# A change to a kernel

A Trainium2 kernel in raw Bass. Each change is traced through the code before it is run; then its result is given, and at the end why.

## The inputs

From the reference program:

~~~python
D_MODEL = 2048
BATCH = 1
SEQ = 256
DEPTH = 2
N_MIXERS = 2
N_GLA_LAYERS = (DEPTH + 1) // 2
N_FOX_LAYERS = DEPTH // 2
GLA_HEADS = 4
GLA_KEY_DIM = D_MODEL // 2
GLA_VAL_DIM = D_MODEL
GLA_HEAD_K = GLA_KEY_DIM // GLA_HEADS
GLA_HEAD_V = GLA_VAL_DIM // GLA_HEADS
GLA_GATE_RANK = 16
GLA_GATE_TEMP = 16.0
GLA_CHUNK = 64
GLA_IN = 2 * GLA_KEY_DIM + 2 * GLA_VAL_DIM + GLA_GATE_RANK
FOX_HEAD_DIM = 128
FOX_HEADS = D_MODEL // FOX_HEAD_DIM
FOX_BLOCK = 128
FOX_IN = 4 * D_MODEL + FOX_HEADS
D_FF = ((8 * D_MODEL + 2) // 3 + 255) // 256 * 256
RMS_EPS = 1e-6
kernel_name = "hybrid_gla_fox_interleaved"
_drawn_inputs = setup_inputs
def setup_inputs(seed: int = 0) -> dict:
    key = jax.random.key(seed)
    ks = jax.random.split(key, 17)
    f32 = jnp.float32
    def nrm(k, shape, scale):
        return jax.random.normal(k, shape, f32) * scale
    D = D_MODEL
    return {
        "x": nrm(ks[0], (BATCH, SEQ, D), 1.0),
        "norm_mix": 1.0 + nrm(ks[1], (DEPTH, D), 0.02),
        "norm_ffn": 1.0 + nrm(ks[2], (DEPTH, D), 0.02),
        "gla_w_in": nrm(ks[3], (N_GLA_LAYERS, D, GLA_IN), D ** -0.5),
        "gla_w_g2": nrm(ks[4], (N_GLA_LAYERS, GLA_GATE_RANK, GLA_KEY_DIM), GLA_GATE_RANK ** -0.5),
        "gla_b_g2": nrm(ks[5], (N_GLA_LAYERS, GLA_KEY_DIM), 0.02),
        "gla_o_gain": 1.0 + nrm(ks[6], (N_GLA_LAYERS, GLA_HEAD_V), 0.02),
        "gla_w_o": nrm(ks[7], (N_GLA_LAYERS, GLA_VAL_DIM, D), GLA_VAL_DIM ** -0.5),
        "fox_w_in": nrm(ks[8], (N_FOX_LAYERS, D, FOX_IN), D ** -0.5),
        "fox_b_f": 1.0 + nrm(ks[9], (N_FOX_LAYERS, FOX_HEADS), 0.1),
        "fox_q_gain": 1.0 + nrm(ks[10], (N_FOX_LAYERS, FOX_HEAD_DIM), 0.02),
        "fox_k_gain": 1.0 + nrm(ks[11], (N_FOX_LAYERS, FOX_HEAD_DIM), 0.02),
        "fox_w_o": nrm(ks[12], (N_FOX_LAYERS, D, D), D ** -0.5),
        "ffn_w_gate": nrm(ks[13], (DEPTH, D, D_FF), D ** -0.5),
        "ffn_w_up": nrm(ks[14], (DEPTH, D, D_FF), D ** -0.5),
        "ffn_w_down": nrm(ks[15], (DEPTH, D_FF, D), D_FF ** -0.5),
    }
def setup_inputs(seed=0):
    import zlib
    import numpy as np
    out = dict(_drawn_inputs(seed))
    spreads = {}
    factors = {'norm_ffn': 3.019,
     'gla_b_g2': 8.0,
     'gla_o_gain': 4.389,
     'fox_b_f': 36.2,
     'fox_q_gain': 32.992,
     'fox_k_gain': 34.592}
    for name, (base, spread) in spreads.items():
        noise = np.random.default_rng([zlib.crc32(name.encode()), seed]).standard_normal(out[name].shape)
        drawn = base * np.exp(spread * noise) if base else spread * noise
        out[name] = __import__('jax').numpy.asarray(drawn.astype(out[name].dtype))
    for name, factor in factors.items():
        out[name] = (out[name] * factor).astype(out[name].dtype)
    return out
~~~

## The kernel

This version passes the check below. Parts that the changes do not touch are left out, as marked.

~~~python
from contextlib import ExitStack
import numpy as np
import concourse.bass as bass
from concourse import mybir
F32 = mybir.dt.float32
F32R = mybir.dt.float32r
U32 = mybir.dt.uint32
ALU = mybir.AluOpType
ACT = mybir.ActivationFunctionType
AX = mybir.AxisListType
P = 128
Q = 32
SLOTS = 4
KC_CHUNK = 2
N = 512
TB = 2
# ... lines 17 to 19 left out
class Lin:
    def __init__(self, base, per=0, reg=None):
        self.base, self.per, self.reg = base, per, reg
    def __add__(self, k):
        return Lin(self.base + k, self.per, self.reg)
    def __mul__(self, k):
        return Lin(self.base * k, self.per * k, self.reg)
    def rounds(self):
        assert self.per % SLOTS == 0
        return Lin(self.base // SLOTS, self.per // SLOTS, self.reg)
    @property
    def v(self):
        return self.base if self.reg is None else self.reg * self.per + self.base
def wait(eng, sem, count):
    if count.reg is not None or count.base > 0:
        eng.wait_ge(sem, count.v)
def build(nc, x, norm_mix, norm_ffn, gla_w_in, gla_w_g2, gla_b_g2, gla_o_gain, gla_w_o,
          fox_w_in, fox_b_f, fox_q_gain, fox_k_gain, fox_w_o, w_gate, w_up, w_down, out):
    S, D = x.shape[1], x.shape[2]
    KC = D // P
    DT = D // N
    CH = KC // KC_CHUNK
    DFF = w_gate.shape[2]
    FT = DFF // N
    HC = DFF // P
# ... lines 45 to 49 left out
    GH = D // HV
# ... lines 51 to 53 left out
    QT = KD // N
# ... lines 55 to 63 left out
    G = {}
# ... lines 65 to 67 left out
        G[name] = g
        g += tiles
    SEVEN = 4
# ... lines 71 to 79 left out
    GU0, GU1 = 3, FT - 1
    GU = GU1 - GU0
    ORDER_GU = [("one", 0, j) for j in range(1, 7)] + [("seven", 0, 0), ("seven", 1, 0), ("one", 0, 7)]         + [("one", 1, j) for j in range(1, CH)]
    def down_step(layer, pp, j):
        return layer * (GU + DT // 2 * SEVEN) + GU + pp * SEVEN + j
    def gate_step(layer, i):
        base = layer * (GU + DT // 2 * SEVEN) - GU0
        return Lin(base + i) if isinstance(i, int) else Lin(base, 1, i)
# ... lines 88 to 93 stand in the diff
    DONE = LAST0 + 5
    C_GV = C["gla_in"] + 2 * QT * CH
    C_FV = C["fox_in"] + 2 * DT * CH
    ctx = ExitStack()
    with ctx:
        def sb(name, shape, dt=F32):
            return ctx.enter_context(nc.sbuf_tensor(name, shape, dt))
        def sem(name):
            return ctx.enter_context(nc.semaphore(name))
# ... lines 103 to 114 left out
        stage = sb("stage", [P, TB, N])
# ... lines 116 to 138 left out
        base = -(-nc.sbuf_base // 512) * 512
        room = [0]
        def at(name, shape, offset, dt=F32):
            size = 4 * int(np.prod(shape[1:]))
            room[0] = max(room[0], offset + size)
            return nc.alloc_sbuf_tensor_at(name, shape, dt, offset=base + offset)
        K = 1024
        ht_hi = at("ht_hi", [P, HC, S], 0, F32R)
        ht_lo = at("ht_lo", [P, HC, S], 44 * K, F32R)
        hraw = at("ht_raw", [P, N // P, S], 88 * K)
# ... lines 149 to 172 left out
        ac = at("gla_ac", [P, GH, P], 86 * K)
# ... lines 174 to 179 left out
        fwn = at("fox_wn", [P, NCOLS], 64 * K)
        fwn_hl = at("fox_wn_hl", [P, NCOLS], 68 * K, F32R)
        fz = at("fox_z", [FH, 5, S], 72 * K)
        psums = at("fox_sums", [P, 2, FH], 91 * K)
        prec = at("fox_rec", [P, 2, FH], 91 * K + 128)
        pmax = at("fox_max", [P, 2, 2], 91 * K + 256)
        assert base + room[0] <= nc.sbuf_usable_end, (base, room[0], nc.sbuf_usable_end)
        def over(name, shape, address, dt=F32):
            return nc.alloc_sbuf_tensor_at(name, shape, dt, offset=address)
# ... lines 189 to 194 stand in the diff
        xs_hi, xs_lo = (at(f"x_sum_{i}", [P, 4, P], (34 + 44 * (i == "lo")) * K, F32R) for i in ("hi", "lo"))
        xs_raw = at("x_sum_raw", [P, 4, P], 78 * K)
        d_hi = over("diff_hi", [P, 4, N], xt_at + xt_half, F32R)
        d_lo = over("diff_lo", [P, 4, N], xt_at + 3 * xt_half, F32R)
        d_raw = over("diff_raw", [P, 4, N], xt_at + 3 * xt_half)
# ... lines 200 to 202 left out
        tp = ctx.enter_context(nc.psum_tensor("tp", [P, 4, S], F32))
        wk = ctx.enter_context(nc.psum_tensor("wk", [P, 2, N], F32))
# ... lines 205 to 216 left out
        staged, turned, tp_hi, tp_lo = sem("staged"), sem("turned"), sem("tp_hi_read"), sem("tp_lo_read")
# ... lines 218 to 240 left out
                                                            sem("prob_turned"), sem("prob_T_done"))
        neg_made = sem("causal_mask_made")
        fv_done, og_done, pv_mm, rec_done = sem("fox_v_done"), sem("og_done"), sem("pv_product"), sem("rec_done")
        sum_raw, sum_hi, sum_lo = sem("sums_made"), sem("sums_high"), sem("sums_low")
        diff_raw, diff_hi, diff_lo, diff_used = (sem("differences_made"), sem("differences_high"),
# ... lines 246 to 251 stand in the diff
        seven_acc = [tp[:, 2 * i:2 * i + 2, :].rearrange("p a t -> p (a t)") for i in range(2)]             + [wk[:, i, :] for i in range(2)]
        block = ctx.enter_context(nc.Block())
        GAIN_MIX0, GAIN_MIX1, GAIN_FFN0, GAIN_FFN1, GAIN_O, BIAS_G, GAIN_QK = 0, 16, 32, 48, 64, 68, 76
        ROW_LOADS = 5
        @block.sync
        def _(sp):
            def load(src, row, col, c, j):
                slot = j % SLOTS
                wait(sp, lo_done, c + (j - SLOTS + 1))
                sp.dma_start(
                    raw[:, slot, :].rearrange("p (k n) -> p k n", n=N),
                    src[row:row + KC_CHUNK * P, bass.ds(col, N) if not isinstance(col, int) else slice(col, col + N)]
                    .rearrange("(k p) n -> p k n", p=P)).then_inc(landed[slot], 16)
            def project(src, col0, tiles, c0):
                with sp.Fori(0, tiles // 2) as i:
                    for j in range(2 * CH):
# ... lines 268 to 280 stand in the diff
                    .then_inc(x_landed[h], 16)
            x_before = {0: (0,), 1: (1,), 2: (2,), 3: (3,), 4: (4, 5), 5: (6,), 6: (7,)}
            for j in range(2 * CH):
                for h in x_before.get(j, ()):
                    load_x(h)
                load(gla_w_in[0], j % CH * KC_CHUNK * P, j // CH * N, Lin(C["gla_in"]), j)
# ... lines 287 to 293 left out
            for b in range(TB):
                sp.wait_ge(staged, G["ffn1"] + FT + DT + b)
                sp.dma_start(out[0, b * P:(b + 1) * P, (DT - 1) * N:DT * N], stage[:, b, :]).then_inc(last_stored, 16)
            sp.wait_ge(last_stored, 16 * TB)
        @block.tensor
        def _(pe):
            def turn(n, second=ident):
                wait(pe, tp_hi, n)
                wait(pe, tp_lo, n)
                wait(pe, staged, n + 1)
# ... lines 304 to 307 left out
                last.then_inc(turned, 1)
            def tile(pair, c, off, hi, lo, chunks=CH, turn_n=None, mid=None, before=None, ready=None,
                     rows_first=False, second=ident):
                for j in range(chunks):
                    if before is not None:
                        before(j)
                    if ready is not None and j == chunks - 2:
                        pe.wait_ge(tp_hi, ready)
                        pe.wait_ge(tp_lo, ready)
                    if j == 4:
                        if turn_n is not None:
                            turn(turn_n, second)
                        if mid is not None:
                            mid()
                    if j == 6 and turn_n is not None:
                        wait(pe, tp_hi, turn_n + 1)
                        wait(pe, tp_lo, turn_n + 1)
                    slot = (c.base + off + j) % SLOTS
                    wait(pe, lo_done, c + (off + j + 1))
                    order = [(r, b) for r in range(KC_CHUNK) for b in range(TB)]
                    if rows_first and j == chunks - 1:
                        order = [(r, b) for b in range(TB) for r in range(KC_CHUNK)]
                    for r, b in order:
                        k = j * KC_CHUNK + r
                        wh = w_hi[:, slot, r * N:(r + 1) * N]
                        wl = w_lo[:, slot, r * N:(r + 1) * N]
                        o = acc[:, pair, b, :]
                        xh, xl = hi[:, k, b * P:(b + 1) * P], lo[:, k, b * P:(b + 1) * P]
                        pe.matmul(o, xh, wh, start=(k == 0), stop=False)
                        pe.matmul(o, xh, wl, start=False, stop=False)
                        last = pe.matmul(o, xl, wh, start=False, stop=(k == chunks * KC_CHUNK - 1))
                        if rows_first and j == chunks - 1 and (r, b) == (KC_CHUNK - 1, 0):
                            last.then_inc(rows_summed, 1)
                    last.then_inc(chunk_used, 1)
# ... lines 342 to 369 left out
            def gate_up(layer, c_up, i):
# ... lines 371 to 446 left out
            def out_and_ffn(c_o, g_o, c_up, g_up, c_down, g_down, second):
# ... lines 448 to 452 left out
                with pe.Fori(1, GU0) as i:
                    cc = Lin(c_up, 2 * CH, i)
# ... lines 455 to 626 left out
        def _(ac):
            chain = [0]
            def link(ins):
                ins.then_inc(act_chain, 1)
                chain[0] += 1
                ac.wait_ge(act_chain, chain[0])
            def hi(c, j):
# ... lines 634 to 638 left out
            def tile(c, off, empty, turned_tile=None, mid=None, chunks=CH, after_8=None, swapped_tile=None):
                for j in range(3):
                    hi(c, off + j)
                if empty is not None:
                    empty()
                for j in range(3, 7):
                    hi(c, off + j)
                if turned_tile is not None:
                    turned_tile()
                if mid is not None:
                    mid()
                hi(c, off + 7)
                if swapped_tile is not None:
                    swapped_tile()
                if chunks > CH:
                    if after_8 is not None:
                        after_8()
                    long_tail(c, off)
# ... lines 657 to 687 left out
            def gate_up(layer, c_up, i, silu, turn):
                c = gate_chunk(c_up, i)
                for n, (kind, t, j) in enumerate(ORDER_GU):
                    if (kind, t) == ("seven", 1):
                        slot = (c.base + n) % SLOTS
                        wait(ac, landed[slot], (c + n).rounds() * 16 + 16)
                        wait(ac, chunk_used, c + (n + 1 - SLOTS))
                        nc.scalar.activation(w_hi[:, slot, N:2 * N], raw[:, slot, N:2 * N],
                                             ACT.Copy).then_inc(hi_done, 1)
                        wait(ac, diff_raw, gate_step(layer, i) + 1)
                        nc.scalar.activation(g_hi[:, :, :], g_raw[:, :, :], ACT.Copy).then_inc(diff_hi, 1)
                    else:
                        hi(c, n)
                    if n == 12:
                        wait(ac, diff_used, gate_step(layer, i) + 1)
                        nc.scalar.activation(g_sum[:, 0, :], seven_acc[0], ACT.Copy).then_inc(p1_gate, 1)
                    if n == 14:
                        silu()
                        turn()
            def x_sums_hi(layer):
                ac.wait_ge(x_sum_raw, layer + 1)
                nc.scalar.activation(xs_hi[:, :, :], xs_raw[:, :, :], ACT.Copy).then_inc(x_sum_hi, 1)
            def squares(n, norm, t):
                src = stage[:, :, :] if n is not None else xres[:, :, t * N:(t + 1) * N]
                if n is not None:
                    ac.wait_ge(staged, n + 1)
                elif t:
                    ac.wait_ge(squared, t)
                for b in range(TB):
                    last = nc.scalar.activation(act[:, b, :], src[:, b, :], ACT.Square,
                                                accum_out=sumsq[:, norm, b, t:t + 1])
                last.then_inc(squared, 1)
            def turn_x(n, gain, t, src=tp):
                ac.wait_ge(turned, n + 1)
                for kk in range(4):
                    k = 4 * t + kk
# ... lines 724 to 734 stand in the diff
                    nc.scalar.activation(yt_hi[:, 4 * t:4 * t + 4, :], tp[:, :, :], ACT.Copy).then_inc(tp_hi, 1)
                    return
                for kk in range(4):
                    last = nc.scalar.activation(yt_hi[:, 4 * t + kk, :], tp[:, kk, :], ACT.Copy,
                                                scale=gcol[:, gain + kk:gain + kk + 1])
                last.then_inc(tp_hi, 1)
            def scaled(dst, pair, used, scale, func, done, free=None):
                wait(ac, chunk_used, used)
                if free is not None:
                    wait(ac, turned, free)
# ... lines 745 to 748 left out
            def narrow_split(src, hl, which):
                ac.wait_ge(narrow_landed[which], 16)
                nc.scalar.activation(hl[:, :], src[:, :], ACT.Copy).then_inc(narrow_hi, 1)
            def narrow_read(which):
                ac.wait_ge(narrow_mm, which + 1)
                nc.scalar.activation(narrow[:, :], wk[0:R, 0, 0:S], ACT.Copy)
                nc.scalar.activation(narrow_low[:, :], wk[Q:Q + R, 0, 0:S], ACT.Copy).then_inc(narrow_out, 1)
            def out_and_ffn(c_o, g_o, c_up, g_up, c_down, g_down, norm, first, first_turn, after):
                gain = (0, GAIN_FFN0, 0, GAIN_FFN1)[norm]
                for t in range(DT):
# ... lines 759 to 764 stand in the diff
                    wait(ac, chunk_used, Lin(c_up + CH, 2 * CH, i) if reg else Lin(c_up + (2 * count + 1) * CH))
# ... lines 766 to 771 stand in the diff
                    last.then_inc(gate_done, 1)
                tile(Lin(c_up), 0, lambda: squares(g_o + 3, norm, 3), lambda: turn_x(g_o + 3, gain, 3))
                layer = int(g_down is None)
                tile(Lin(c_up), CH, lambda: silu(None), lambda: x_sums_hi(layer))
# ... lines 776 to 782 stand in the diff
                    wait(ac, gate_joined, gate_count(layer, i) + 1)
                    for b in range(TB):
# ... lines 785 to 798 stand in the diff
                    gain = GAIN_MIX1
                    for t, pp, n in ((0, 0, DONE + 6), (1, 1, 4), (2, 1, DONE + 6)):
                        events[pp, n] = lambda t=t: squares(g_down + t, after, t)
                        events[pp, n + 6] = lambda t=t: turn_x(g_down + t, GAIN_MIX1, t, hraw)
                down(c_down, layer, events)
            def load_narrow(dst, src, which):
                ac.wait_ge(pad_made, 1 + which)
                ac.dma_start(dst[:, 0:KC * NW].rearrange("p (k r) -> p k r", r=NW)[:, :, 0:R],
                             src.rearrange("(k p) r -> p k r", p=P)).then_inc(narrow_landed[which], 16)
# ... lines 808 to 819 left out
            def small_loads(j):
# ... lines 821 to 829 left out
                elif j == 3:
                    ac.wait_ge(g2_zero, 1)
                    for q in range(3):
                        ac.dma_start(w_g2[q * Q:q * Q + R, :], gla_w_g2[0]).then_inc(small_landed, 16)
# ... lines 834 to 989 left out
            def prob_read(h0):
                for h in (h0, h0 + 1):
                    ac.wait_ge(prob_turned, h + 1)
                    src = tp[:, 2 * (h % 2):2 * (h % 2) + 2, :].rearrange("p a t -> p (a t)")
# ... lines 994 to 1019 left out
        def _(ve):
            chain = [0]
            def link(ins):
                ins.then_inc(dve_chain, 1)
                chain[0] += 1
                ve.wait_ge(dve_chain, chain[0])
# ... lines 1026 to 1030 left out
            def tile(c, off, empty=None, turned_tile=None, mid=None, chunks=CH, late=None, swaps=None, after_8=None,
                     swapped_tile=None):
                for j in range(8):
                    lo(c, off + j)
                    if j == 2 and empty is not None:
                        empty()
                    if j == 3 and late is not None:
                        late()
                    if j == 6 and turned_tile is not None:
                        turned_tile()
                    if j == 6 and mid is not None:
                        mid()
                    if swaps is not None:
                        swaps(j)
                if swapped_tile is not None:
                    swapped_tile()
                if chunks > CH:
                    if after_8 is not None:
                        after_8()
                    with ve.Fori(0, 3) as i:
                        for j in range(SLOTS):
                            lo(Lin(c.base + off + 8, SLOTS, i), j)
                    for j in range(20, HCH):
                        lo(c, off + j)
            def add_x(n, m, pair, used, t, saved):
                ve.wait_ge(chunk_used, used)
                ve.wait_ge(turned, n)
# ... lines 1058 to 1061 left out
                nc.vector.tensor_tensor(stage[:, :, :], acc[:, pair, :, :], xres[:, :, t * N:(t + 1) * N],
                                        ALU.add).then_inc(staged, 1)
            def turn_x(n, gain, t, src=tp):
                ve.wait_ge(tp_hi, n + 1)
# ... lines 1066 to 1070 left out
                last.then_inc(tp_lo, 1)
            QUADS = [(i, j) for i in range(4) for j in range(4)]
            def swap_h(n, first, count):
                if first == 0:
                    wait(ve, staged, n + 1)
                    wait(ve, tp_hi, n)
                    wait(ve, tp_lo, n)
                src = stage[:, :, :].rearrange("p b (k c) -> p b k c", c=P)
                dst = hraw[:, :, :].rearrange("p k (b t) -> p b k t", t=P)
                for i, j in QUADS[first:first + count]:
                    last = nc.vector.transpose(dst[32 * j:32 * j + 32, :, :, 32 * i:32 * i + 32],
# ... lines 1082 to 1103 stand in the diff
                ii = i % (SEVEN // 2)
                nc.vector.tensor_tensor(s_lo[ii][:, :, :, :], s_raw[ii][:, :, :, :], s_hi[ii][:, :, :, :].bitcast(F32),
                                        ALU.subtract).then_inc(sum_lo, 1)
            def x_sums(layer):
                x4 = hraw[:, 0:KC_CHUNK, :]
                link(nc.vector.tensor_tensor(x4, xt_hi[:, 0:KC_CHUNK, :].bitcast(F32),
                                             xt_lo[:, 0:KC_CHUNK, :].bitcast(F32), ALU.add))
                a11, a12, a21, a22 = (hraw[:, r, b * P:(b + 1) * P] for b in range(TB) for r in range(KC_CHUNK))
                nc.vector.tensor_tensor(xs_raw[:, 2, :], a11, a21, ALU.subtract)
                link(nc.vector.tensor_tensor(xs_raw[:, 0, :], a21, a22, ALU.add))
                link(nc.vector.tensor_tensor(xs_raw[:, 1, :], xs_raw[:, 0, :], a11, ALU.subtract))
                nc.vector.tensor_tensor(xs_raw[:, 3, :], a12, xs_raw[:, 1, :], ALU.subtract).then_inc(x_sum_raw, 1)
            def x_sums_low(layer):
                ve.wait_ge(x_sum_raw, layer + 1)
                ve.wait_ge(x_sum_hi, layer + 1)
                nc.vector.tensor_tensor(xs_lo[:, :, :], xs_raw[:, :, :], xs_hi[:, :, :].bitcast(F32),
                                        ALU.subtract).then_inc(x_sum_lo, 1)
            def gate_up(layer, c_up, i, hidden, turn, swap):
# ... lines 1122 to 1124 left out
                for n, (kind, t, j) in enumerate(ORDER_GU):
                    a = (c.base + n) % SLOTS
                    if (kind, t) == ("seven", 0):
# ... lines 1128 to 1132 left out
                        nc.vector.tensor_tensor(g_raw[:, 0:2, :], two, raw[:, a:b + 1, 0:N],
                                                ALU.subtract).then_inc(diff_part, 1)
                        wait(ve, diff_part, gate_count(layer, i, 2) + 1)
                        nc.vector.tensor_tensor(g_raw[:, 2, :], raw[:, b, N:2 * N], g_raw[:, 0, :],
                                                ALU.subtract).then_inc(diff_part, 1)
                        wait(ve, diff_part, gate_count(layer, i, 2) + 2)
                        nc.vector.tensor_tensor(g_raw[:, 3, :], raw[:, a, N:2 * N], g_raw[:, 2, :],
                                                ALU.subtract).then_inc(diff_raw, 1)
                    if (kind, t) == ("seven", 1):
                        wait(ve, hi_done, c + (n + 1))
                        nc.vector.tensor_tensor(w_lo[:, a, N:2 * N], raw[:, a, N:2 * N],
                                                w_hi[:, a, N:2 * N].bitcast(F32), ALU.subtract).then_inc(lo_done, 1)
                        wait(ve, diff_hi, step + 1)
                        nc.vector.tensor_tensor(g_lo[:, :, :], g_raw[:, :, :], g_hi[:, :, :].bitcast(F32),
                                                ALU.subtract).then_inc(diff_lo, 1)
                    else:
# ... lines 1149 to 1161 stand in the diff
                        nc.vector.tensor_tensor(g_sum[:, 2, :], seven_acc[1], g_sum[:, 2, :], ALU.add)
                        wait(ve, gate_sums, sums + 2)
                        nc.vector.tensor_tensor(g_sum[:, 3, :], seven_acc[1], g_sum[:, 1, :],
                                                ALU.add).then_inc(gate_sums, 1)
                        wait(ve, chunk_used, c + 9)
                        nc.vector.tensor_tensor(act[:, :, :], acc[:, 0, :, :], g_sum[:, 0:2, :],
                                                ALU.add).then_inc(gate_joined, 1)
                    if n == 14:
                        turn()
            def differences(c, n, step):
# ... lines 1172 to 1180 left out
                nc.vector.tensor_tensor(d_raw[:, 3, :], raw[:, a, N:2 * N], d_raw[:, 2, :],
                                        ALU.subtract).then_inc(diff_raw, 1)
            def join(g, t, part):
# ... lines 1184 to 1186 left out
                if part == 0:
                    ve.wait_ge(p1_read, g + 1)
                    nc.vector.tensor_tensor(x[0][0], x[0][0], u[0], ALU.add).then_inc(x_joined, 1)
                    nc.vector.tensor_tensor(u[0], p6, u[0], ALU.add).then_inc(u_made, 1)
                elif part == 1:
                    ve.wait_ge(u_made, 4 * g + 1)
                    nc.vector.tensor_tensor(u[1], p7, u[0], ALU.add).then_inc(u_made, 1)
                    nc.vector.tensor_tensor(u[2], p5, u[0], ALU.add).then_inc(u_made, 1)
                elif part == 2:
                    ve.wait_ge(u_made, 4 * g + 3)
                    nc.vector.tensor_tensor(u[3], p5, u[1], ALU.add).then_inc(u_made, 1)
                    nc.vector.tensor_tensor(x[0][1], x[0][1], u[1], ALU.add).then_inc(x_joined, 1)
# ... lines 1199 to 1223 left out
            def turn_y(n, t, gain):
# ... lines 1225 to 1235 left out
                last.then_inc(tp_lo, 1)
            def narrow_split(src, hl, which):
                ve.wait_ge(narrow_hi, which + 1)
                w, v = (t[:, 0:KC * NW].rearrange("p (k r) -> p k r", r=NW) for t in (src, hl))
                nc.vector.tensor_tensor(v[:, :, Q:Q + R], w[:, :, 0:R], v[:, :, 0:R].bitcast(F32),
                                        ALU.subtract).then_inc(narrow_lo, 1)
            def sum_narrow(which):
                ve.wait_ge(narrow_out, which + 1)
                nc.vector.tensor_tensor(narrow[:, :], narrow[:, :], narrow_low[:, :],
                                        ALU.add).then_inc(narrow_sum, 1)
                ve.wait_ge(narrow_sum, which + 1)
            def out_and_ffn(c_o, g_o, c_up, g_up, c_down, g_down, m, norm, first, first_turn, saved):
# ... lines 1248 to 1256 left out
                def hidden(i):
                    wait(ve, chunk_used, Lin(c_up + (i.base + 1) * 2 * CH, i.per * 2 * CH, i.reg))
                    wait(ve, gate_done, i + ((norm // 2) * FT + 1))
                    wait(ve, turned, i + g_up)
                    if i.reg is None and i.base == 0:
                        ve.wait_ge(squared, m + DT)
                        ve.wait_ge(x_saved, saved + DT)
                        ve.wait_ge(rstd_ready, norm + 1)
                    for b in range(TB):
                        last = nc.vector.scalar_tensor_tensor(
                            out=stage[:, b, :], in0=acc[:, 1, b, :], scalar=rstd[:, norm, b:b + 1],
                            in1=act[:, b, :], op0=ALU.mult, op1=ALU.mult)
# ... lines 1269 to 1290 stand in the diff
                    wait(ve, chunk_used, end)
                    wait(ve, gate_sums, gate_count(layer, i, 3))
                    nc.vector.tensor_tensor(g_sum[:, 2:4, :], acc[:, 1, :, :], g_sum[:, 2:4, :],
                                            ALU.add).then_inc(up_joined, 1)
                    wait(ve, gate_done, (Lin(i) if isinstance(i, int) else Lin(0, 1, i)) + layer * FT)
                    wait(ve, turned, (Lin(i) if isinstance(i, int) else Lin(0, 1, i)) + (g_up - 1))
                    wait(ve, up_joined, gate_count(layer, i))
                    for b in range(TB):
                        last = nc.vector.scalar_tensor_tensor(
# ... lines 1300 to 1322 stand in the diff
                for t, pp, n in ((0, 0, DONE + 4), (1, 1, 2), (2, 1, DONE + 4)):
                    used = c_down + (t + 1) * HCH if t % 2 else c_down + (t // 2) * 2 * HCH + LAST0 + 1
                    if layer:
                        events[pp, n] = lambda t=t, used=used: last_x(t, used)
                        continue
                    events[pp, n] = lambda t=t, used=used: add_x(g_down + t, m + DT + t if t else None, t % 2, used, t,
                                                                 saved + DT + t)
                    swapped(g_down + t, pp, (3, 4, 5, 8) if t % 2 else range(n + 1, n + 5))
                    events[pp, n + 9] = lambda t=t: turn_x(g_down + t, GAIN_MIX1, t, hraw)
# ... lines 1332 to 1345 left out
            def swap_qk(t, first, count):
# ... lines 1347 to 1349 left out
                src = stage[:, :, :].rearrange("p b (k c) -> p b k c", c=P)
                dst = (qT if t < QT else kT)[:, f:f + 4, :].rearrange("p k (b t) -> p b k t", t=P)
# ... lines 1352 to 1433 left out
            def keep(m):
# ... lines 1435 to 1438 left out
                if m:
                    src = wk[:, 0, :].rearrange("p (h t) -> p h t", h=GH)
# ... lines 1441 to 1449 left out
                for b in range(TB):
                    dst = a0[:, :, 0:P] if b == 0 else a1[:, :, :]
# ... lines 1452 to 1483 left out
            for t in range(2 * QT + 2 * DT):
# ... lines 1485 to 1492 left out
                else:
                    tile(c0, t * CH, lambda: after(t - 1), None, jobs.get((t, 1)),
                         swaps=qk_swaps(t - 1) if t <= 2 * QT else None)
# ... lines 1496 to 1498 left out
            def swap_heads(t, first):
                if first == 0:
                    ve.wait_ge(fqk_staged, t + 1)
                src = stage[:, :, :].rearrange("p b (k c) -> p b k c", c=P)
                dst = fqk[:, 4 * t:4 * t + 4, :].rearrange("p k (b t) -> p b k t", t=P)
# ... lines 1504 to 1508 left out
            def head_swaps(early, late):
                def swaps(j):
# ... lines 1511 to 1529 left out
            for t in range(2, 2 * DT):
                tile(Lin(cf), t * CH, fz_read if t == 3 else None, None, minus_c if t == 4 else None,
                     swaps=head_swaps(t - 2, t - 1))
# ... lines 1533 to 1583 left out
            for t in range(1, 2 * DT):
                tile(Lin(C_FV), t * CH, lambda: after1(t - 1), None, jobs.get((t, 1)),
                     swaps=head_swaps(7, None) if t == 1 else None)
# ... lines 1587 to 1606 left out
        def _(po):
            chain = [0]
            def link(ins):
                ins.then_inc(pool_chain, 1)
                chain[0] += 1
                po.wait_ge(pool_chain, chain[0])
# ... lines 1613 to 1648 left out
            for m, sign in ((len(LEVELS) - 1, 1), (len(LEVELS), -1)):
                link(nc.gpsimd.memset(masks[:, m, :], 1.0))
                last = nc.gpsimd.affine_select(out=masks[:, m, :], in_=masks[:, m, :], compare_op=ALU.is_ge, fill=0.0,
                                               base=-1, pattern=[[sign, P]], channel_multiplier=-sign)
# ... lines 1653 to 1741 left out
~~~

## The check

Each version is built for the chip and then run in the instruction-level simulator with its race detector on. The run must end, and the outputs must be finite and agree with the reference within bounds. A version can fail by a data race, a semaphore race, a deadlock, NaN or inf, wrong values, a read of memory that it has not written, or a refusal by the build. The simulator fills memory that was never written with NaN and refuses most reads of bytes that still belong to an earlier tile. The race detector takes semaphore waits and drains, with what follows from them, as order. Queue order serves between TensorE's matmuls and transposes, except in the row-tile case below; on another engine it does not order a compute instruction's write after an earlier compute instruction's read, whatever the distance. It also counts as data races, when nothing orders them, two engines on one PSUM bank and 32-partition quadrant, reads included; two matmuls from different row tiles of one tiling mode into one bank and quadrant; and two Pool instructions in which different Q7 cores both read or both write the same 16 partitions, the cores being counted from each operand's start partition. A wait on an engine's compute instruction covers its earlier compute instructions. Most reads of SBUF or PSUM bytes last written under another tensor's name are refused, padding included.

## Change 1, to the kernel above

~~~diff
--- before.py
+++ after.py
@@ -88,6 +88,8 @@
     def gate_count(layer, i, per=1):
         base = layer * GU - GU0
         return Lin((base + i) * per) if isinstance(i, int) else Lin(base * per, per, i)
+    def gate_tile(layer, i):
+        return Lin(layer * FT + i) if isinstance(i, int) else Lin(layer * FT, 1, i)
     def gate_chunk(c_up, i):
         return Lin(c_up + 2 * CH * i) if isinstance(i, int) else Lin(c_up, 2 * CH, i)
     LAST0 = max(n for n, (kind, t, j) in enumerate(ORDER) if t == 0 or kind == "seven")
@@ -189,6 +191,8 @@
         s_raw = [over(f"sum_raw{i}", [P, 2, 4, P], a) for i, a in enumerate(s_at)]
         s_lo = [over(f"sum_lo{i}", [P, 2, 4, P], a, F32R) for i, a in enumerate(s_at)]
         xt_half = 4 * KC * S // 2
+        ht_sq = act[:, :, :].rearrange("p b n -> p (b n)").rearrange("p (j f) -> p j f", j=4)
+        HQ = hraw[:, :, :].rearrange("p i (e c) -> p e i c", c=Q)
         g_hi = at("gate_diff_hi", [P, 4, N], 36 * K, F32R)
         g_lo = at("gate_diff_lo", [P, 4, N], 80 * K, F32R)
         g_raw, g_sum = at("gate_diff_raw", [P, 4, N], 80 * K), at("gate_product_sums", [P, 4, N], 80 * K)
@@ -246,6 +250,7 @@
                                                  sem("differences_low"), sem("seven_products"))
         x_sum_raw, x_sum_hi, x_sum_lo = sem("x_sums_made"), sem("x_sums_high"), sem("x_sums_low")
         diff_part = sem("first_differences_made")
+        moved = sem("squares_moved")
         p1_gate, gate_sums, gate_joined, up_joined = (sem("first_gate_product_read"), sem("gate_sums_made"),
                                                       sem("gate_joined"), sem("up_joined"))
         p1_read, u_made, x_joined = sem("first_product_read"), sem("product_sums_made"), sem("x_joined")
@@ -268,13 +273,31 @@
                         load(src, j % CH * KC_CHUNK * P, i * (2 * N) + (col0 + j // CH * N),
                              Lin(c0, 2 * CH, i), j)
             def swiglu(layer, c_up, c_down):
+                g_up = G[f"ffn{layer}"]
+                def move(t):
+                    n = g_up + t
+                    sp.wait_ge(turned, n + 1)
+                    sp.wait_ge(tp_hi, n)
+                    sp.wait_ge(tp_lo, n)
+                    if t == 0:
+                        sp.wait_ge(x_sum_raw, layer + 1)
+                    elif t <= SEVEN // 2:
+                        sp.wait_ge(sum_raw, layer * (SEVEN // 2) + t)
+                    for i in range(4):
+                        for j in range(4):
+                            sp.dma_start(hraw[Q * j:Q * j + Q, i, :], ht_sq[Q * i:Q * i + Q, j, :]) \
+                                .then_inc(moved, 16)
                 plain = [("one", j // CH, j % CH) for j in range(2 * CH)]
                 for i in range(FT):
                     for n, (kind, t, j) in enumerate(ORDER_GU if GU0 <= i < GU1 else plain):
                         load((w_gate, w_up)[t][layer], j * KC_CHUNK * P, i * N, gate_chunk(c_up, i), n)
+                        if i and n == CH - 1:
+                            move(i - 1)
                 for i in range(DT // 2):
                     for n, (kind, t, j) in enumerate(ORDER):
                         load(w_down[layer], j * KC_CHUNK * P, i * (2 * N) + t * N, Lin(c_down + 2 * HCH * i), n)
+                        if i == 0 and n == CH - 1:
+                            move(FT - 1)
             def load_x(h):
                 s = slice(h * KC_CHUNK * P, (h + 1) * KC_CHUNK * P)
                 sp.dma_start(xres[:, :, s], x[0, :, s].rearrange("(b p) n -> p b n", p=P)) \
@@ -724,11 +747,11 @@
                     last = nc.scalar.activation(xt_hi[:, k, :], src[:, kk, :], ACT.Copy,
                                                 scale=gcol[:, gain + k:gain + k + 1])
                 last.then_inc(tp_hi, 1)
-            def turn_h(n, t):
-                wait(ac, turned, n + 1)
-                nc.scalar.activation(ht_hi[:, bass.ds(t.v * 4, 4), :] if t.reg is not None
-                                     else ht_hi[:, 4 * t.base:4 * t.base + 4, :],
-                                     hraw[:, :, :], ACT.Copy).then_inc(tp_hi, 1)
+            def turn_h(layer, n, t):
+                wait(ac, moved, (t + (layer * FT + 1)) * 256)
+                dst = ht_hi[:, bass.ds(t.v * 4, 4), :] if t.reg is not None else ht_hi[:, 4 * t.base:4 * t.base + 4, :]
+                nc.scalar.activation(dst.rearrange("p k (b i c) -> p (k b) i c", b=TB, c=Q), HQ,
+                                     ACT.Copy).then_inc(tp_hi, 1)
             def turn_y(n, t, gain):
                 ac.wait_ge(turned, n + 1)
                 if gain is None:
@@ -759,6 +782,7 @@
                     tile(Lin(c_o), t * CH, first if t == 0 else lambda: squares(g_o + t - 1, norm, t - 1),
                          first_turn if t == 0 else None,
                          swapped_tile=(lambda: turn_x(g_o + t - 1, gain, t - 1, hraw)) if t else None)
+                layer = int(g_down is None)
                 def silu(i):
                     count = i if isinstance(i, int) else 0
                     reg = i is not None and not isinstance(i, int)
@@ -766,6 +790,7 @@
                     wait(ac, staged, Lin(g_up, 1, i) if reg else Lin(g_up + count))
                     if i is None:
                         ac.wait_ge(rstd_ready, norm + 1)
+                    wait(ac, moved, gate_tile(layer, i or 0) * 256)
                     for b in range(TB):
                         last = nc.scalar.activation(act[:, b, :], acc[:, 0, b, :], ACT.Silu,
                                                     scale=rstd[:, norm, b:b + 1])
@@ -776,7 +801,7 @@
                 for i in range(1, 1 + SEVEN // 2):
                     cc = Lin(c_up + i * 2 * CH)
                     tile(cc, 0, None)
-                    tile(cc, CH, lambda: silu(i), lambda: turn_h(Lin(g_up - 1 + i), Lin(i - 1)))
+                    tile(cc, CH, lambda: silu(i), lambda: turn_h(layer, Lin(g_up - 1 + i), Lin(i - 1)))
                     sums_hi(layer * (SEVEN // 2) + i - 1)
                 assert GU0 == 1 + SEVEN // 2
                 def silu_joined(i):
@@ -785,14 +810,14 @@
                         last = nc.scalar.activation(act[:, b, :], act[:, b, :], ACT.Silu,
                                                     scale=rstd[:, norm, b:b + 1])
                     last.then_inc(gate_done, 1)
-                gate_up(layer, c_up, GU0, lambda: silu_joined(GU0), lambda: turn_h(Lin(g_up - 1 + GU0), Lin(GU0 - 1)))
+                gate_up(layer, c_up, GU0, lambda: silu_joined(GU0), lambda: turn_h(layer, Lin(g_up - 1 + GU0), Lin(GU0 - 1)))
                 with ac.Fori(GU0 + 1, GU1) as i:
-                    gate_up(layer, c_up, i, lambda: silu_joined(i), lambda: turn_h(Lin(g_up - 1, 1, i), Lin(-1, 1, i)))
+                    gate_up(layer, c_up, i, lambda: silu_joined(i), lambda: turn_h(layer, Lin(g_up - 1, 1, i), Lin(-1, 1, i)))
                 for i in range(GU1, FT):
                     cc = Lin(c_up + i * 2 * CH)
                     tile(cc, 0, None)
-                    tile(cc, CH, lambda: silu(i), lambda: turn_h(Lin(g_up - 1 + i), Lin(i - 1)))
-                events = {(0, 10): lambda: turn_h(Lin(g_up + FT - 1), Lin(FT - 1))}
+                    tile(cc, CH, lambda: silu(i), lambda: turn_h(layer, Lin(g_up - 1 + i), Lin(i - 1)))
+                events = {(0, 10): lambda: turn_h(layer, Lin(g_up + FT - 1), Lin(FT - 1))}
                 for pp in range(DT // 2):
                     events[pp, DONE] = lambda pp=pp: read_p1(layer * (DT // 2) + pp)
                 if not layer:
@@ -1082,22 +1107,28 @@
                                                src[32 * i:32 * i + 32, :, :, 32 * j:32 * j + 32])
                 if first + count == len(QUADS):
                     last.then_inc(turned, 1)
-            def turn_h(n, t):
-                wait(ve, turned, n + 1)
+            def squares_h(n):
+                wait(ve, staged, n + 1)
+                dst = ht_sq.rearrange("p j (k b c) -> p b k j c", b=TB, c=Q)
+                for b in range(TB):
+                    last = nc.vector.transpose(dst[:, b], stage[:, b, :].rearrange("p (k j c) -> p k j c", j=4, c=Q))
+                last.then_inc(turned, 1)
+            def turn_h(layer, n, t):
+                wait(ve, moved, (t + (layer * FT + 1)) * 256)
                 wait(ve, tp_hi, n + 1)
                 s = bass.ds(t.v * 4, 4) if t.reg is not None else slice(4 * t.base, 4 * t.base + 4)
-                nc.vector.tensor_tensor(ht_lo[:, s, :], hraw[:, :, :], ht_hi[:, s, :].bitcast(F32),
-                                        ALU.subtract).then_inc(tp_lo, 1)
+                hi, low = (h[:, s, :].rearrange("p k (b i c) -> p (k b) i c", b=TB, c=Q) for h in (ht_hi, ht_lo))
+                nc.vector.tensor_tensor(low, HQ, hi.bitcast(F32), ALU.subtract).then_inc(tp_lo, 1)
             def sums(i):
-                src = hraw[:, :, :].rearrange("p (j r) (b t) -> p j r b t", r=KC_CHUNK, t=P)
-                a11, a12, a21, a22 = (src[:, :, r, b, :] for b in range(TB) for r in range(KC_CHUNK))
-                dst = s_raw[i % (SEVEN // 2)]
+                src = hraw[:, :, :].rearrange("p i (j r b c) -> p r b j i c", r=KC_CHUNK, b=TB, c=Q)
+                a11, a12, a21, a22 = (src[:, r, b] for b in range(TB) for r in range(KC_CHUNK))
+                dst = s_raw[i % (SEVEN // 2)][:, :, :, :].rearrange("p j d (i c) -> p d j i c", c=Q)
                 if i >= SEVEN // 2:
                     ve.wait_ge(diff_used, down_step(i // (SEVEN // 2) - 1, DT // 2 - 1, SEVEN - 1) + 1)
-                nc.vector.tensor_tensor(dst[:, :, 2, :], a11, a21, ALU.subtract)
-                link(nc.vector.tensor_tensor(dst[:, :, 0, :], a21, a22, ALU.add))
-                link(nc.vector.tensor_tensor(dst[:, :, 1, :], dst[:, :, 0, :], a11, ALU.subtract))
-                nc.vector.tensor_tensor(dst[:, :, 3, :], a12, dst[:, :, 1, :], ALU.subtract).then_inc(sum_raw, 1)
+                nc.vector.tensor_tensor(dst[:, 2], a11, a21, ALU.subtract)
+                link(nc.vector.tensor_tensor(dst[:, 0], a21, a22, ALU.add))
+                link(nc.vector.tensor_tensor(dst[:, 1], dst[:, 0], a11, ALU.subtract))
+                nc.vector.tensor_tensor(dst[:, 3], a12, dst[:, 1], ALU.subtract).then_inc(sum_raw, 1)
             def sums_lo(i):
                 ve.wait_ge(sum_raw, i + 1)
                 ve.wait_ge(sum_hi, i + 1)
@@ -1149,13 +1180,14 @@
                         lo(c, n)
                     if n == 2:
                         hidden()
-                    if n in (3, 4, 5, 8, 9, 10, 11, 12):
-                        swap(2 * (n - 3) if n < 6 else 2 * (n - 5))
+                    if n == 3:
+                        swap()
                     if n == 12:
                         wait(ve, p1_gate, gate_count(layer, i) + 1)
                         nc.vector.tensor_tensor(g_sum[:, 2, :], seven_acc[2], g_sum[:, 0, :],
                                                 ALU.add).then_inc(gate_sums, 1)
                     if n == 13:
+                        wait(ve, moved, gate_tile(layer, i) * 256)
                         wait(ve, gate_sums, sums + 1)
                         nc.vector.tensor_tensor(g_sum[:, 1, :], seven_acc[3], g_sum[:, 2, :],
                                                 ALU.add).then_inc(gate_sums, 1)
@@ -1269,22 +1301,20 @@
                     last.then_inc(staged, 1)
                 tile(Lin(c_up), 0, lambda: add_o(3), lambda: turn_x(g_o + 3, gain, 3))
                 tile(Lin(c_up), CH, mid=lambda: x_sums(norm // 2))
-                def gate_swaps(n):
-                    return lambda j: swap_h(n, 2 * (j - 3), 2) if j >= 3 else None
-                def up_swaps(n):
-                    return lambda j: swap_h(n, 10 + 2 * j, 2) if j < 3 else None
-                tile(Lin(c_up), 2 * CH, lambda: hidden(Lin(0)), swaps=gate_swaps(Lin(g_up)))
+                def squares(n):
+                    return lambda j: squares_h(n) if j == 3 else None
+                tile(Lin(c_up), 2 * CH, lambda: hidden(Lin(0)), swaps=squares(Lin(g_up)))
                 layer = norm // 2
                 def turn_sums(n, i):
-                    turn_h(n, Lin(i))
+                    turn_h(layer, n, Lin(i))
                     sums(layer * (SEVEN // 2) + i)
-                tile(Lin(c_up), 3 * CH, None, lambda: turn_sums(Lin(g_up), 0), swaps=up_swaps(Lin(g_up)))
+                tile(Lin(c_up), 3 * CH, None, lambda: turn_sums(Lin(g_up), 0))
                 x_sums_low(layer)
                 for i in range(2, 1 + SEVEN // 2):
                     sums_lo(layer * (SEVEN // 2) + i - 2)
                     n = Lin(g_up - 1 + i)
-                    tile(Lin(c_up + i * 2 * CH), 0, lambda: hidden(Lin(i - 1)), swaps=gate_swaps(n))
-                    tile(Lin(c_up + i * 2 * CH), CH, None, lambda: turn_sums(n, i - 1), swaps=up_swaps(n))
+                    tile(Lin(c_up + i * 2 * CH), 0, lambda: hidden(Lin(i - 1)), swaps=squares(n))
+                    tile(Lin(c_up + i * 2 * CH), CH, None, lambda: turn_sums(n, i - 1))
                 sums_lo(layer * (SEVEN // 2) + SEVEN // 2 - 1)
                 def hidden_joined(i):
                     end = gate_chunk(c_up, i)
@@ -1300,23 +1330,24 @@
                             out=stage[:, b, :], in0=g_sum[:, 2 + b, :], scalar=rstd[:, norm, b:b + 1],
                             in1=act[:, b, :], op0=ALU.mult, op1=ALU.mult)
                     last.then_inc(staged, 1)
-                gate_up(layer, c_up, GU0, lambda: hidden(Lin(GU0 - 1)), lambda: turn_h(Lin(g_up - 1 + GU0), Lin(GU0 - 1)),
-                        lambda first: swap_h(Lin(g_up - 1 + GU0), first, 2))
+                gate_up(layer, c_up, GU0, lambda: hidden(Lin(GU0 - 1)), lambda: turn_h(layer, Lin(g_up - 1 + GU0), Lin(GU0 - 1)),
+                        lambda: squares_h(Lin(g_up - 1 + GU0)))
                 with ve.Fori(GU0 + 1, GU1) as i:
-                    gate_up(layer, c_up, i, lambda: hidden_joined(i), lambda: turn_h(Lin(g_up - 1, 1, i), Lin(-1, 1, i)),
-                            lambda first: swap_h(Lin(g_up - 1, 1, i), first, 2))
+                    gate_up(layer, c_up, i, lambda: hidden_joined(i), lambda: turn_h(layer, Lin(g_up - 1, 1, i), Lin(-1, 1, i)),
+                            lambda: squares_h(Lin(g_up - 1, 1, i)))
                 for i in range(GU1, FT):
                     cc = Lin(c_up + 2 * CH * i)
                     n = Lin(g_up - 1 + i)
-                    tile(cc, 0, lambda: hidden_joined(i) if i == GU1 else hidden(Lin(i - 1)), swaps=gate_swaps(n))
-                    tile(cc, CH, None, lambda: turn_h(n, Lin(i - 1)), swaps=up_swaps(n))
+                    tile(cc, 0, lambda: hidden_joined(i) if i == GU1 else hidden(Lin(i - 1)),
+                         swaps=squares(n))
+                    tile(cc, CH, None, lambda: turn_h(layer, n, Lin(i - 1)))
                 events = {}
                 def swapped(n, pp, at):
                     for i, where in enumerate(at):
                         events[pp, where] = lambda i=i: swap_h(Lin(n), 4 * i, 4)
                 events[0, 2] = lambda: hidden(Lin(FT - 1))
-                swapped(g_up + FT - 1, 0, (3, 4, 5, 8))
-                events[0, 11] = lambda: turn_h(Lin(g_up + FT - 1), Lin(FT - 1))
+                events[0, 3] = lambda: squares_h(Lin(g_up + FT - 1))
+                events[0, 11] = lambda: turn_h(layer, Lin(g_up + FT - 1), Lin(FT - 1))
                 for pp in range(DT // 2):
                     for part in range(4):
                         events[pp, DONE + part] = lambda pp=pp, part=part: join(layer * (DT // 2) + pp, 2 * pp, part)
~~~

### Trace

1. The hunks, in order.
- `gate_tile(layer, i)` is a count, `layer*FT+i`.
- `ht_sq` is a view of `act` as [P,4,256]. `HQ` is a view of `hraw` as [P,8,4,32].
- `moved` is a new semaphore.
- In `swiglu`, SP gains `move(t)`: 16 DMAs from `ht_sq` to `hraw`, +16 each, 256 in all. It is called after load n == 7 of the next tile and, for the last tile, of the first down pass.
- ACT `turn_h` waits on `moved` and reads `HQ`. `silu` gains a wait on `moved`; `layer` is set earlier.
- DVE gains `squares_h`, two 128-partition transposes of `stage` into `act`. `turn_h` and `sums` use the new layout.
- `gate_up` calls `swap()` once at n == 3 and waits on `moved` at n == 13.
- Call sites change; `swap_h` leaves the FFN's hidden tiles and stays for the residual tiles.

2. Sizes. D_FF is 5632, so FT = 11. KC = 16, CH = 8, GU0 = 3, GU1 = 10. `moved` ends at 22*256 = 5632. `act` holds 1024 floats per partition, and so does 4x256.

3. Is the data map right? For each `b`, the input is `stage[:, b, :]` as `p k j c`. The Trainium skill's VectorE page says the transpose works on independent 32x32 blocks. The input stage[32i+r, b, 128k+32j+c] therefore lands in ht_sq[32i+c, j, (k b r)]. The DMA `hraw[Q*j:Q*j+Q, i, :], ht_sq[Q*i:Q*i+Q, j, :]` puts it at hraw[32j+c, i, (k b r)]. This is feature 128k+p with p = 32j+c, token 128b+32i+r. `HQ` at [p, e=(k b), i, c] then equals the destination view `p (k b) i c` of `ht_hi`, whose flat index within k is 128b+32i+c. The two agree.

4. `sums`: `p i (j r b c) -> p r b j i c` with r = b = 2, c = 32 gives j = 2 and k = 2j+r, as the old `(j r)` did. The four views come in the same order, `for b ... for r`. The destination `p j d (i c) -> p d j i c` gives `dst[:, 2]` the shape [128,2,4,32], token i*32+c. Same values, same slots.

5. Legality. The tensor_tensor operands have three free dims, [8,4,32] and [2,4,32], within the three 3-D patterns the skill gives for that layout. Transpose operands are [128,4,4,32] on both sides; the output steps are 64, 256 and 1. The old call also had three free dims. Partitions come from dim 0 alone. All DVE inputs start at partition 0. The DMAs are [32,256] SBUF to SBUF with contiguous rows, one partition dim each side.

6. Who owns `act` when `squares_h` writes it? `hidden` reads `in1=act[:, b, :]` on the same engine, where queue order does not cover a write after a read. `wait(ve, staged, n + 1)` is on the increment of `hidden`'s last instruction, which closes it. ACT's earlier write of `act` is ordered by `gate_done`, which `hidden` awaits.

7. Can `act` be overwritten while the DMAs still read it?
- Tile 1: `silu(1)` waits `gate_tile(0,1)*256` = 256, all of move(0).
- Tile 5 (loop): DVE writes `act` at n == 13 after waiting 5*256 = 1280, all of move(4). `silu_joined` follows through `gate_joined`.
- Tile 10: `silu(10)` waits 2560.
- Layer 1, tile 0: `silu(None)` uses `i or 0`, giving 11*256, already reached. `silu` is never given a register.
- After tile 10: ACT's `squares` write `act` at (0, DONE+6), and DONE = LAST0 + 5. ACT's `turn_h` at (0,10) waits 11*256. ORDER's own lines are left out, but a pass that covers 11 tiles' rows puts LAST0 well beyond 5. The later squares are therefore after the wait.

8. Is `hraw` free when move(t) writes it?
- t = 0: `x_sum_raw >= layer+1` covers `x_sums`' reads and writes. `tp_hi` and `tp_lo` at g_up cover the `turn_x` reads.
- t = 1: `sum_raw >= 2*layer+1`, with tp counts at g_up+1, covers turn_h(0) and sums(0).
- t = 2: `sum_raw >= 2*layer+2`.
- t = 3 to 10: only `turn_h` read it, and both tp counts cover that.

The residual `swap_h` then writes `hraw` on DVE, after DVE's own `moved` wait in `turn_h` for tile 10 and the tp waits it keeps.

9. Can a `moved` wait be filled by the wrong DMAs? The skill's DMA page warns that two DMAs in flight on one semaphore can meet a partial count. Here every wait is for a multiple of 256. move(t+1) starts only after tp_hi and tp_lo from `turn_h` of tile t, and each of those had awaited all 256 of move(t). At most one tile's 16 DMAs are outstanding, and their full total is awaited. In the register form, `Lin(-1, 1, i)` plus layer*FT+1, times 256, gives per 256 and base layer*FT*256, so i*256 in layer 0: the count for tile i-1. Correct.

10. Deadlock? SP blocks in move(i-1) after load 7 of tile i. Load 7 itself needs lo_done of chunk 3. DVE reaches `squares_h` after chunk 3, with `hidden` after chunk 2, and both depend on the previous tile's PE and ACT work. For i >= 2 the tp counts come from tile i-1's second half; for i = 1 they come from `turn_x` in tile 0's first half.

In `gate_up`, the seven-step at n == 6 uses chunks 6 and 7, both issued before the block. The `moved` waits stand at n == 13 and 14, or in the second tile's j == 3 and j == 6, after the move is issued. In the down pass `squares_h` is at event 3 and `turn_h` at 10 and 11, around load 7. No cycle appears.

11. Removed waits. `swap_h`'s `staged`, `tp_hi` and `tp_lo` leave DVE for hidden tiles. `stage` reuse still rests on `turned`, now raised by the second transpose; it covers the first, and `hidden` waits on it. `ht_lo` tile 9 lies at 80K, over `g_sum[0:2]`. DVE's reads there precede `gate_joined`, then ACT's `silu_joined`, then ACT's later `tp_hi`, which DVE awaits. Tile 10's bytes at 84K follow `hidden_joined`'s read through `staged`.

12. Weighing. No fault is left in the printed lines. The riskiest new access is the DMA read of `act` beside the next writer, closed by `wait(ve, moved, gate_tile(layer, i) * 256)` and the like wait in `silu`. What remains open is builder acceptance of the rearranged views and of the 128-partition transpose. The forecast is a pass.

Verdict before the run: it passes the check (chance of passing: 83 in 100).

### Result

The version passed the check. It also gave the right result on a Trainium2 chip.

## Why change 1 passed

A near version read memory that it had not written, or went out of bounds:

~~~text
RuntimeError: Attempt to read data for sbuf tensor x_sum_lo_98 (id: 88) accessed memory that's potentially conflicting with
  - ht_squares_92 (line 144, 
~~~

From that version to this one (the hunks that bear on the fault; 6 others are left out):

~~~diff
--- before.py
+++ after.py
@@ -89,4 +89,6 @@
         base = layer * GU - GU0
         return Lin((base + i) * per) if isinstance(i, int) else Lin(base * per, per, i)
+    def gate_tile(layer, i):
+        return Lin(layer * FT + i) if isinstance(i, int) else Lin(layer * FT, 1, i)
     def gate_chunk(c_up, i):
         return Lin(c_up + 2 * CH * i) if isinstance(i, int) else Lin(c_up, 2 * CH, i)
@@ -190,5 +192,5 @@
         s_lo = [over(f"sum_lo{i}", [P, 2, 4, P], a, F32R) for i, a in enumerate(s_at)]
         xt_half = 4 * KC * S // 2
-        ht_sq = at("ht_squares", [P, HC, S], 44 * K)
+        ht_sq = act[:, :, :].rearrange("p b n -> p (b n)").rearrange("p (j f) -> p j f", j=4)
         HQ = hraw[:, :, :].rearrange("p i (e c) -> p e i c", c=Q)
         g_hi = at("gate_diff_hi", [P, 4, N], 36 * K, F32R)
@@ -284,5 +286,5 @@
                     for i in range(4):
                         for j in range(4):
-                            sp.dma_start(hraw[Q * j:Q * j + Q, i, :], ht_sq[Q * i:Q * i + Q, 4 * t + j, :]) \
+                            sp.dma_start(hraw[Q * j:Q * j + Q, i, :], ht_sq[Q * i:Q * i + Q, j, :]) \
                                 .then_inc(moved, 16)
                 plain = [("one", j // CH, j % CH) for j in range(2 * CH)]
@@ -788,4 +791,5 @@
                     if i is None:
                         ac.wait_ge(rstd_ready, norm + 1)
+                    wait(ac, moved, gate_tile(layer, i or 0) * 256)
                     for b in range(TB):
                         last = nc.scalar.activation(act[:, b, :], acc[:, 0, b, :], ACT.Silu,
@@ -1104,8 +1108,7 @@
                 if first + count == len(QUADS):
                     last.then_inc(turned, 1)
-            def squares_h(n, t):
+            def squares_h(n):
                 wait(ve, staged, n + 1)
-                s = bass.ds(t.v * 4, 4) if t.reg is not None else slice(4 * t.base, 4 * t.base + 4)
-                dst = ht_sq[:, s, :].rearrange("p j (k b c) -> p b k j c", b=TB, c=Q)
+                dst = ht_sq.rearrange("p j (k b c) -> p b k j c", b=TB, c=Q)
                 for b in range(TB):
                     last = nc.vector.transpose(dst[:, b], stage[:, b, :].rearrange("p (k j c) -> p k j c", j=4, c=Q))
@@ -1185,4 +1188,5 @@
                                                 ALU.add).then_inc(gate_sums, 1)
                     if n == 13:
+                        wait(ve, moved, gate_tile(layer, i) * 256)
                         wait(ve, gate_sums, sums + 1)
                         nc.vector.tensor_tensor(g_sum[:, 1, :], seven_acc[3], g_sum[:, 2, :],
~~~

The change holds because `ht_sq` is only a view of `act`, 4 KiB per partition, so the transposed squares take no bytes that belong to another live tensor.

The near version used `at("ht_squares", [P, HC, S], 44 * K)`: 44*256*4 = 45056 bytes, 44K to 88K. `xs_lo` lies at (34+44)K, 78K to 80K, inside tile 8's rows (76K to 80K). The message reports a read of `x_sum_lo` conflicting with `ht_squares`. Likely, in the loop's last trip, i = 9, `squares_h` wrote tile 8 at n == 3, before that trip's seven products had read the x sums; the PE lines are left out. `ht_lo`, at the same address, gets tile 8 only at n == 14. The deciding rule is the check's: most reads of bytes last written under another tensor's name are refused, and this read of `x_sum_lo` was.

Sharing `act` brings its own hazard: the next gate result may overwrite rows that SP's DMAs still read. `wait(ac, moved, gate_tile(layer, i or 0) * 256)` in `silu`, and the like wait at n == 13 on DVE, hold that write until all 16 DMAs of every earlier tile have landed. Leaving those waits out is not run.

The trace in hindsight. The forecast was right. Step 7 decided it, by setting each `act` write against the `moved` counts; step 9 made those counts safe. One sentence of step 11 is false: the `staged` wait does not leave DVE for the hidden tiles, because `squares_h` keeps `wait(ve, staged, n + 1)`, on which step 6 rests; only the `tp_hi` and `tp_lo` waits move, to SP's `move`.

Step 7 leaned on a guess about the left-out ORDER ("well beyond 5"). It was not needed: DONE+6 is LAST0+11, past event 10 for any LAST0 from 0 up.

The pass settles the doubt in step 12 about rearranged views and the 128-partition transpose: the build took them, and the chip's result was right.

To carry over. When a staging buffer is laid over existing SBUF, work out which rows each trip writes and compare them with every tensor at those addresses that is still to be read. When it shares a live buffer instead, find the wait that holds the next writer until the DMAs' full count.
